# A change to a kernel

A Trainium2 kernel in Tile. Each change is traced through the code before it is run; then its result is given, and at the end why.

## The inputs

From the reference program:

~~~python
D_MODEL = 1024
BATCH = 1
SEQ = 1024
DEPTH = 2
FOX_HEADS = 8
FOX_HEAD_DIM = 64
FOX_WIDTH = FOX_HEADS * FOX_HEAD_DIM
RET_HEADS = 4
RET_HEAD_DIM = 128
RET_WIDTH = RET_HEADS * RET_HEAD_DIM
MIX_WIDTH = FOX_WIDTH + RET_WIDTH
IN_COLS = 3 * FOX_WIDTH + FOX_HEADS + 4 * RET_WIDTH
D_FF = 4 * D_MODEL
Q_BLOCK = 128
RET_CHUNK = 128
ROPE_BASE = 10000.0
LN_EPS = 1e-5
GN_EPS = 1e-5
DEEPNORM_ALPHA = (2 * DEPTH) ** 0.25
DEEPNORM_BETA = (8 * DEPTH) ** -0.25
kernel_name = "fox_retention_hybrid_deepnorm"
SPLITS = [FOX_WIDTH, 2 * FOX_WIDTH, 3 * FOX_WIDTH, 3 * FOX_WIDTH + FOX_HEADS,
          3 * FOX_WIDTH + FOX_HEADS + RET_WIDTH, 3 * FOX_WIDTH + FOX_HEADS + 2 * RET_WIDTH,
          3 * FOX_WIDTH + FOX_HEADS + 3 * RET_WIDTH]
_drawn_inputs = setup_inputs
def setup_inputs(seed: int = 0) -> dict:
    key = jax.random.key(seed)
    ks = jax.random.split(key, 12)
    f32 = jnp.float32
    x = jax.random.normal(ks[0], (BATCH, SEQ, D_MODEL), f32)
    w_in = jax.random.normal(ks[1], (DEPTH, D_MODEL, IN_COLS), f32) * D_MODEL ** -0.5
    col = jnp.arange(IN_COLS)
    is_value = (((col >= SPLITS[1]) & (col < SPLITS[2]))
                | ((col >= SPLITS[5]) & (col < SPLITS[6])))
    w_in = w_in * jnp.where(is_value, DEEPNORM_BETA, 1.0).astype(f32)
    w_out = jax.random.normal(ks[2], (DEPTH, MIX_WIDTH, D_MODEL), f32) * (MIX_WIDTH ** -0.5 * DEEPNORM_BETA)
    w_ff1 = jax.random.normal(ks[3], (DEPTH, D_MODEL, D_FF), f32) * (D_MODEL ** -0.5 * DEEPNORM_BETA)
    w_ff2 = jax.random.normal(ks[4], (DEPTH, D_FF, D_MODEL), f32) * (D_FF ** -0.5 * DEEPNORM_BETA)
    ln1_g = 1.0 + 0.02 * jax.random.normal(ks[5], (DEPTH, D_MODEL), f32)
    ln1_b = 0.02 * jax.random.normal(ks[6], (DEPTH, D_MODEL), f32)
    ln2_g = 1.0 + 0.02 * jax.random.normal(ks[7], (DEPTH, D_MODEL), f32)
    ln2_b = 0.02 * jax.random.normal(ks[8], (DEPTH, D_MODEL), f32)
    b_forget = jax.random.uniform(ks[9], (DEPTH, FOX_HEADS), f32, 1.0, 5.0)
    ret_gn_g = 1.0 + 0.02 * jax.random.normal(ks[10], (DEPTH, RET_HEADS, RET_HEAD_DIM), f32)
    return {"x": x, "w_in": w_in, "w_out": w_out, "w_ff1": w_ff1, "w_ff2": w_ff2,
            "ln1_g": ln1_g, "ln1_b": ln1_b, "ln2_g": ln2_g, "ln2_b": ln2_b,
            "b_forget": b_forget, "ret_gn_g": ret_gn_g}
def setup_inputs(seed=0):
    import zlib
    import numpy as np
    out = dict(_drawn_inputs(seed))
    spreads = {}
    factors = {'ret_gn_g': 8.0}
    for name, (base, spread) in spreads.items():
        noise = np.random.default_rng([zlib.crc32(name.encode()), seed]).standard_normal(out[name].shape)
        drawn = base * np.exp(spread * noise) if base else spread * noise
        out[name] = __import__('jax').numpy.asarray(drawn.astype(out[name].dtype))
    for name, factor in factors.items():
        out[name] = (out[name] * factor).astype(out[name].dtype)
    return out
~~~

## The kernel

This version passes the check below. Parts that the changes do not touch are left out, as marked.

~~~python
from contextlib import ExitStack
import numpy as np
import concourse.bass as bass
import concourse.tile as tile
from concourse import mybir
from concourse._compat import with_exitstack
F32 = mybir.dt.float32
F32R = mybir.dt.float32r
BF16 = mybir.dt.bfloat16
AF = mybir.ActivationFunctionType
ALU = mybir.AluOpType
PSUM = bass.MemoryType.PSUM
DRAM = bass.MemoryType.DRAM
P = 128
S = 1024
D = 1024
L = 2
FH, FD = 8, 64
RH, RD = 4, 128
NT = S // P
C_FQ, C_FK, C_FV = 0, 512, 1024
C_RQ, C_RK, C_RV, C_RG = 1544, 2056, 2568, 3080
ALPHA = (2 * L) ** 0.25
EPS = 1e-5
NEG = -1.0e30
BIG = 3.0e38
NM = 32
PRODUCTS = (1, 6, 2, 7, 5, 4, 3)
E_AHEAD = 4
E_STAGE = 4
E_RING = 6
E_GROUP = 4
E_EARLY = 4
LEAD = 6
TR_LAG = 2
LEAD_ORDER = (0, None, 1, None, 2, None, 3, None, 0, 1, 2, 3, 4, 5, 4, 5)
SPAN = 3.0
HALF_ROOM = 56
ACT_SLOTS = 11
RING = 4
AHEAD = 2
SC_BUFS = 4
PT_BUFS = 3
DEPTH = 2
LAG = 5
FILL = (18, 18, 18, 18, 18, 18, 4, 4)
QK_STEPS = 36
def _consts():
    half = RD // 2
    inv = np.float32(10000.0) ** (-np.arange(half, dtype=np.float32) / np.float32(half))
    ang = np.arange(S, dtype=np.float32)[:, None] * inv.astype(np.float32)[None, :]
    rope = np.stack([np.cos(ang), np.sin(ang)], axis=1).astype(np.float32)
    eye = np.eye(P, dtype=np.float32)
    j, i = np.meshgrid(np.arange(P), np.arange(P), indexing="ij")
    keep = (j <= i).astype(np.float32)
    neg = np.where(i <= j, 0.0, NEG).astype(np.float32)
    tok = np.arange(S, dtype=np.float64)
    gam = 1.0 - 2.0 ** (-5.0 - np.arange(RH, dtype=np.float64))
    gq = gam[None, :] ** (tok[:, None] - S / 2)
    gk = gam[None, :] ** (S / 2 - tok[:, None]) * RD**-0.5
    def cols(g):
        return g.astype(np.float32).reshape(NT, P, RH).transpose(1, 0, 2).reshape(P, NT * RH)
    cst = np.concatenate([eye, keep, keep, neg, cols(gq), cols(gk)], axis=1)
    return np.ascontiguousarray(cst), np.ascontiguousarray(rope)
@with_exitstack
def hybrid_trunk(ctx: ExitStack, tc, x, w_in, w_out, w_ff1, w_ff2, ln1_g, ln1_b, ln2_g, ln2_b,
                 b_forget, ret_gn_g, cst_d, rope_d, out):
    nc = tc.nc
    A, V, G, PE, SP = nc.scalar, nc.vector, nc.gpsimd, nc.tensor, nc.sync
    cp = ctx.enter_context(tc.tile_pool(name="cp", bufs=1))
    sp = ctx.enter_context(tc.tile_pool(name="sp", bufs=1))
    act = ctx.enter_context(tc.tile_pool(name="act", bufs=ACT_SLOTS))
    wp = ctx.enter_context(tc.tile_pool(name="wp", bufs=RING))
    dp = ctx.enter_context(tc.tile_pool(name="dp", bufs=1, space=DRAM))
    ps_mm = ctx.enter_context(tc.tile_pool(name="psmm", bufs=2, space=PSUM))
    ps_qk = ctx.enter_context(tc.tile_pool(name="psqk", bufs=2, space=PSUM))
    ps_tr = ctx.enter_context(tc.tile_pool(name="pstr", bufs=2, space=PSUM))
    ps_pv = ctx.enter_context(tc.tile_pool(name="pspv", bufs=2, space=PSUM))
    cst = cp.tile([P, 576], F32, tag="cst", name="cst")
    SP.dma_start(cst, cst_d)
    ident = cst[:, 0:128]
    keep2 = cst[:, 128:384]
    gq = cst[:, 512:544]
    gk = cst[:, 544:576]
    ibf = cp.tile([P, P], BF16, tag="ibf", name="ibf")
    V.tensor_copy(ibf, ident)
    mbf = cp.tile([P, P], BF16, tag="mbf", name="mbf")
    V.tensor_copy(mbf, cst[:, 384:512])
    half = cp.tile([P, HALF_ROOM], F32, tag="half", name="half")[:, 0:2]
    V.memset(half, -0.5)
    def small(shape, tag, bufs=2):
        return sp.tile(shape, F32, tag=tag, name=nm(tag), bufs=bufs)
    q_d = dp.tile([FH, 2, FD, S], F32R, tag="q_d", name="q_d")
    k_d = dp.tile([FH, 2, FD, S], F32R, tag="k_d", name="k_d")
    v_d = dp.tile([S, FH, 2, FD], F32R, tag="v_d", name="v_d")
    c_d = dp.tile([FH, S], F32, tag="c_d", name="c_d")
    r_d = dp.tile([S, RH * RD], F32, tag="r_d", name="r_d")
    x_d = dp.tile([S, D], F32, tag="x_d", name="x_d")
    x1_d = dp.tile([S, D], F32, tag="x1_d", name="x1_d")
    h_d = [dp.tile([P, 7, 512], F32, tag=f"h_d{j}", name=f"h_d{j}") for j in range(NM // 2)]
    t_d = [dp.tile([P, 4, 512], F32, tag=f"t_d{j}", name=f"t_d{j}") for j in range(NM // 2)]
    uid = [0]
    def nm(s):
        uid[0] += 1
        return f"{s}_{uid[0]}"
    rot = [0]
    def bank():
        rot[0] += 1
        if rot[0] % 2:
            return ps_mm.tile([P, 512], F32, tag="mm", name=nm("mm"))
        return ps_qk.tile([P, 512], F32, tag="qk", name=nm("qk"))
    def banks(n):
        pools = ((ps_tr, "tr"), (ps_pv, "pv")) if n % 2 == 0 else ((ps_mm, "mm"), (ps_qk, "qk"))
        return [q.tile([P, 512], F32, tag=t, name=nm(t)) for q, t in pools for _ in range(2)]
    waiting = []
    def defer(n, fn):
        waiting.append([n, fn])
    def tick():
        now = []
        for it in waiting:
            it[0] -= 1
            if it[0] <= 0:
                now.append(it)
        for it in now:
            waiting.remove(it)
        for it in now:
            it[1]()
    def settle():
        while waiting:
            tick()
    def split(hi, lo, src, scale=1.0):
        if scale == 1.0:
            A.copy(hi, src)
            V.tensor_tensor(lo, src, hi.bitcast(F32), op=ALU.subtract)
        else:
            A.mul(hi, src, scale)
            V.scalar_tensor_tensor(lo, src, scale, hi.bitcast(F32), op0=ALU.mult, op1=ALU.subtract)
    specs, order, ends = {}, [], []
    def spec(key, ap):
        specs[key] = ap
        order.append(key)
    for l in range(L):
        wi = w_in[l].rearrange("(k p) c -> p k c", p=P)
        wo = w_out[l].rearrange("(k p) c -> p k c", p=P)
        def block(name, c0, n):
            for g in range(2):
                spec((l, name, g), wi[:, 4 * g : 4 * g + 4, c0 : c0 + n])
        block("va", C_FV, 256)
        block("vb", C_FV + 256, 264)
        for r in range(2):
            for name, c0 in (("rq", C_RQ), ("rk", C_RK), ("rg", C_RG), ("rv", C_RV)):
                block((name, r), c0 + 256 * r, 256)
        for p in range(FH // 2):
            for name, c0 in (("fq", C_FQ), ("fk", C_FK)):
                spec((l, name, p), wi[:, :, c0 + 128 * p : c0 + 128 * p + 128])
        for ch in range(2):
            for c in (4, 6, 0, 2):
                spec((l, "wo", ch, c), wo[:, c : c + 2, 512 * ch : 512 * ch + 512])
        ends.append(len(order))
    place = {k: n for n, k in enumerate(order)}
    loaded, emitted, odd_home = {}, [0], [None]
    def load_next(after=None):
        key = order[emitted[0]]
        emitted[0] += 1
        src = specs[key]
        _, kk, cc = src.shape
        odd = key[1] == "vb"
        home, two = (odd_home[0], 1) if odd else (wp, 2)
        tags = ("vst", f"vhi{key[2]}", f"vlo{key[2]}") if odd else ("wst", "whi", "wlo")
        st = home.tile([P, kk, cc], F32, tag=tags[0], name=nm(tags[0]), bufs=two)
        if after is not None:
            V.tensor_copy(st[0:1, 0, 0:1], after)
        SP.dma_start(st, src)
        hi = home.tile([P, kk, cc], F32R, tag=tags[1], name=nm(tags[1]))
        lo = home.tile([P, kk, cc], F32R, tag=tags[2], name=nm(tags[2]))
        split(hi, lo, st)
        loaded[key] = (hi, lo)
    def weight(*key):
        while emitted[0] < min(ends[key[0]], place[key] + 1 + AHEAD):
            load_next()
        return loaded.pop(key)
    def mm3(ps, lhs, rhs, ks, first=True, last=True):
        n = len(ks)
        for i, k in enumerate(ks):
            for j, (a, b) in enumerate(((1, 0), (0, 1), (0, 0))):
                PE.matmul(ps, lhs(a, k), rhs(b, k), start=first and i == 0 and j == 0,
                          stop=last and i == n - 1 and j == 2)
    class Tokens:
        def __init__(self, pool, tag):
            self.t = {}
            self.pool, self.tag = pool, tag
        def tile(self, part, g, h):
            key = (part, g, h)
            if key not in self.t:
                self.t[key] = self.pool.tile([P, 4, 512], F32R, tag=self.tag, name=nm(self.tag))
            return self.t[key]
        def at(self, part, k, t0, n):
            t = self.t[(part, k // 4, t0 // 512)]
            return t[:, k % 4, t0 % 512 : t0 % 512 + n]
    def transpose_in(dst, src, tt, groups=2, banks_of=None):
        for g in range(groups):
            if banks_of is None:
                tr = ps_tr.tile([P, 4, P], F32, tag="tr", name=nm("tr"))
            else:
                tr = banks_of().rearrange("p (a b) -> p a b", b=P)
            for j in range(4):
                PE.transpose(tr[:, j, :], src[:, (4 * g + j) * P : (4 * g + j + 1) * P], ident)
            o = (tt % 4) * P
            split(dst.tile(0, g, tt // 4)[:, :, o : o + P], dst.tile(1, g, tt // 4)[:, :, o : o + P], tr)
    def transpose_half(srcs, scale, bias, dst):
        for kk in range(4):
            for k in (kk, kk + 4):
                tr = ps_tr.tile([P, 4, P], F32, tag="tr", name=nm("tr"))
                for i, src in enumerate(srcs):
                    PE.transpose(tr[:, i, :], src[:, k * P : (k + 1) * P], ident)
                A.activation(dst[k // 4][:, kk, :], tr.rearrange("p a b -> p (a b)"), AF.Identity,
                             bias=bias[:, k : k + 1], scale=scale[:, k : k + 1])
            yield kk
    def rstd_of(mv, n):
        sd = small([P, 2], "sd")[:, 0:n]
        G.tensor_scalar(sd, mv[:, :, 1], EPS, 1.0, op0=ALU.add, op1=ALU.mult)
        rs = small([P, 2], "rs")[:, 0:n]
        G.tensor_tensor(rs, sd, half[:, 0:n], op=ALU.pow)
        nb = small([P, 2], "nb")[:, 0:n]
        V.scalar_tensor_tensor(nb, mv[:, :, 0], -1.0, rs, op0=ALU.mult, op1=ALU.mult)
        return rs, nb
    def layernorm(z, st, g, b):
        mv = small([P, 1, 2], "mv")
        V.bn_aggr(mv[:, 0, :], st)
        V.scalar_tensor_tensor(z, z, mv[:, 0, 0:1], g, op0=ALU.subtract, op1=ALU.mult)
        sd = small([P, 2], "sd")[:, 0:1]
        G.tensor_scalar(sd, mv[:, :, 1], EPS, 1.0, op0=ALU.add, op1=ALU.mult)
        rs = small([P, 2], "rs")[:, 0:1]
        G.tensor_tensor(rs, sd, half[:, 0:1], op=ALU.pow)
        V.scalar_tensor_tensor(z, z, rs, b, op0=ALU.mult, op1=ALU.add)
    def layernorm_halves(z, st, g, b, dst):
# ... lines 237 to 248 left out
    def rows(ap, n):
        return ap.partition_broadcast(n)
    def project_values(l, xT, pool, prepare, z):
        wv = [weight(l, "va", g) for g in range(2)]
        def store(ps, t0, nt, h0):
            vt = pool.tile([P, nt, 4, 2, FD], F32R, tag="vt", name=nm("vt"), bufs=2)
            src = ps.rearrange("p (a b d) -> p a b d", b=2, d=FD)
            v4 = vt.rearrange("p t (a b) s d -> p (t a) (b s) d", b=2)
            split(v4[:, :, 0:4:3, :], v4[:, :, 1:3, :], src)
            dst = v_d[t0 * P : (t0 + nt) * P, h0 : h0 + 4, :, :]
            SP.dma_start(dst.rearrange("(t p) h s d -> p t (h s d)", p=P).bitcast(F32),
                         vt.rearrange("p t h s d -> p t (h s d)").bitcast(F32))
# ... lines 261 to 276 left out
    def forget_sums(z, pool):
        zf = z.rearrange("p t h -> p (t h)")
        n = NT * FH
        def t(name):
            return pool.tile([P, n], F32, tag=name, name=nm(name), bufs=1)
        na, e, u, d, ru, ln, sp = (t(s) for s in ("f_na", "f_e", "f_u", "f_d", "f_ru", "f_ln", "f_sp"))
# ... lines 283 to 290 left out
        V.scalar_tensor_tensor(sp, zf, 0.0, ln, op0=ALU.min, op1=ALU.subtract)
        ones = pool.tile([FH, 512], F32, tag="ones", name=nm("ones"), bufs=1)
        V.memset(ones, 1.0)
        sums = pool.tile([FH, S], F32, tag="f_c", name=nm("f_c"), bufs=1)
        def finish():
            for g in range(2):
                tr = ps_tr.tile([FH, 512], F32, tag="tr", name=nm("tr"))
                for j in range(4):
                    tt = 4 * g + j
                    PE.transpose(tr[:, j * P : (j + 1) * P], sp[:, tt * FH : (tt + 1) * FH], ident)
                V.tensor_tensor_scan(sums[:, 512 * g : 512 * g + 512], ones, tr,
                                     0.0 if g == 0 else sums[:, 511:512], op0=ALU.mult, op1=ALU.subtract)
            SP.dma_start(c_d, sums)
        defer(2, finish)
    def retention(l, r, xT, pool, cos, sin, gn, steps):
        def project(name):
            w = [weight(l, (name, r), g) for g in range(2)]
            for tp in range(NT // 2):
                ps = bank()
                for j in range(2):
                    mm3(ps[:, 256 * j : 256 * j + 256], lambda a, k: xT.at(a, k, (2 * tp + j) * P, P),
                        lambda b, k: w[k // 4][b][:, k % 4, :], range(8))
                yield tp, ps
                tick()
                steps[0] += 1
                if steps[0] % 2 == 0:
                    weight_sums(l, steps[0] // 2 - 1, ps)
        def rotate(name, gt, natural):
            trans = []
            def turn(nat):
                tr = ps_tr.tile([P, 2, 2, P], F32, tag="tr", name=nm("tr"))
                for h in range(2):
                    for j in range(2):
                        PE.transpose(tr[:, h, j, :], nat[:, j, h].rearrange("p a d -> p (a d)"), ident)
                tq = pool.tile([P, 2, 2, P], F32, tag="t" + name, name=nm("t" + name), bufs=4)
                A.copy(tq, tr)
                trans.append(tq)
            for tp, ps in project(name):
                p4 = ps.rearrange("p (t h a d) -> p t h a d", t=2, h=2, a=2)
                ra = pool.tile([P, 2, 2, 2, 64], F32, tag="ra", name=nm("ra"), bufs=2)
                rb = pool.tile([P, 2, 2, 2, 64], F32, tag="rb", name=nm("rb"), bufs=2)
# ... lines 332 to 339 left out
                nat = pool.tile([P, 2, 2, 2, 64], F32, tag="n" + name, name=nm("n" + name), bufs=4 if natural is not None else 2)
# ... lines 341 to 351 left out
        for tp, ps in project("rg"):
            gt = pool.tile([P, 2, 256], F32, tag="gt", name=nm("gt"), bufs=4)
# ... lines 354 to 358 left out
        def scores(tp, j, vt):
            tt = 2 * tp + j
            pa = ps_tr.tile([P, 512], F32, tag="tr", name=nm("tr"))
            for h in range(2):
                PE.matmul(pa[:, h * P : h * P + P], kT[tp][:, h, j, :], qT[tp][:, h, j, :], start=True, stop=True)
            if tt < NT - 1:
                for h in range(2):
                    PE.matmul(pa[:, 256 + h * P : 256 + h * P + P], kn[tp][:, j, h].rearrange("p a d -> p (a d)"),
                              vt[:, j, h, :], start=True, stop=True)
            inner = pool.tile([P, 256], F32, tag="inner", name=nm("inner"), bufs=2)
            V.tensor_tensor(inner, pa[:, 0:256], keep2, op=ALU.mult)
            if tt < NT - 1:
                states[tt + 1] = pool.tile([P, 256], F32, tag="state", name=nm("state"), bufs=3)
# ... lines 372 to 376 left out
        def outputs(tp, j, vt, inner):
            tt = 2 * tp + j
            po = ps_pv.tile([P, 512], F32, tag="pv", name=nm("pv"))
            for h in range(2):
                hs = slice(h * P, h * P + P)
                PE.matmul(po[:, hs], inner[:, hs], vt[:, j, h, :], start=True, stop=tt == 0)
                if tt > 0:
                    PE.matmul(po[:, hs], qT[tp][:, h, j, :], states[tt][:, hs], start=False, stop=True)
            st = small([P, 2, 6], "rst")
            mv = small([P, 2, 2], "rmv")
# ... lines 387 to 390 left out
            on = pool.tile([P, 256], F32, tag="on", name=nm("on"), bufs=2)
# ... lines 392 to 396 left out
        def core(tp, vt):
            inner = [scores(tp, j, vt) for j in range(2)]
            defer(1, lambda: [outputs(tp, j, vt, inner[j]) for j in range(2)])
        for tp, ps in project("rv"):
            vt = pool.tile([P, 2, 2, P], F32, tag="rvt", name=nm("rvt"), bufs=3)
            A.copy(vt.rearrange("p a b c -> p (a b c)"), ps)
            defer(2, lambda tp=tp, vt=vt: core(tp, vt))
    def project_qk(l, p, xT, pool=None):
        for name, dst, scale in (("fq", q_d, FD**-0.5), ("fk", k_d, 1.0)):
            w = weight(l, name, p)
            for hf in range(2):
                ps = ps_mm.tile([P, 512], F32, tag="mm", name=nm("mm"))
# ... lines 409 to 411 left out
                if pool is not None and hf == 1:
                    ev = pool.tile([P, 2, 512], F32R, tag="ev2", name=nm("ev"), bufs=1)
                else:
                    ev = wp.tile([P, 2, 512], F32R, tag="ev", name=nm("ev"), bufs=1)
# ... lines 416 to 421 left out
    def ret_transposes(mr, pool):
        for tt in range(NT):
            t = pool.tile([P, RH * RD], F32, tag="rl", name=nm("rl"), bufs=1)
            SP.dma_start(t, r_d[tt * P : tt * P + P, :])
            transpose_in(mr, t, tt, groups=1)
            yield
    def attention(pool, mixes, fill, need, take):
        pv, heads, sums, rels, pvq = {}, {}, {}, {}, []
        def load(h):
            qs = pool.tile([P, S], F32R, tag="qs", name=nm("qs"), bufs=2)
            SP.dma_start(qs.bitcast(F32), q_d[h].rearrange("s d n -> (s d) n").bitcast(F32))
            ks = []
            for part in range(2):
                kt = pool.tile([P, S], F32R, tag=f"ks{part}", name=nm("ks"), bufs=2)
                for a in range(2):
                    SP.dma_start(kt[64 * a : 64 * a + 64].bitcast(F32), k_d[h, part].bitcast(F32))
                ks.append(kt)
            vp = pool.tile([P, NT, P], F32R, tag="vp", name=nm("vp"), bufs=2)
            SP.dma_start(vp.bitcast(F32), v_d[:, h].rearrange("(t p) s d -> p t (s d)", p=P).bitcast(F32))
            heads[h] = (qs, ks, vp)
        def load_bias(h):
            ncb = pool.tile([P, S], F32, tag="ncb", name=nm("ncb"), bufs=1)
            SP.dma_start(ncb, rows(c_d[h], P))
            ref = small([P, 4], "ref")
            G.tensor_scalar(ref, ncb.rearrange("p (a b) -> p a b", b=256)[:, :, 0], -1.0, 1.0, op0=ALU.mult, op1=ALU.mult)
            sums[h] = (ncb, ref)
        def bias(h, qq):
            ncb, ref = sums[h]
            n = 256 * (qq + 1)
            rel = pool.tile([P, n], F32, tag=f"rel{qq}", name=nm("rel"), bufs=1)
            G.tensor_scalar(rel[:, 0:n], ncb[:, 0:n], ref[:, qq : qq + 1], 1.0, op0=ALU.add, op1=ALU.mult)
            rels[(h, qq)] = rel
        def front(h, qq, probs):
            qs, ks, _ = heads[h]
            n = 256 * (qq + 1)
            rel = rels.pop((h, qq))
            for rb in (2 * qq, 2 * qq + 1):
                ne = (rb + 1) * P
                sc = pool.tile([P, n], F32, tag=f"sc{qq}", name=nm("sc"), bufs=2)
                mx = None
                nw = max(ne, 256)
                cw = 512 if nw <= 512 or nw % 256 == 0 else nw // 2
                for c0 in range(0, nw, cw):
                    w = min(cw, nw - c0)
                    we = min(w, ne - c0)
                    ps = ps_qk.tile([P, 512], F32, tag="qk", name=nm("qk"))
                    last = c0 + w == nw
                    for part in range(2):
                        PE.matmul(ps[:, 0:w], qs[:, rb * P : rb * P + P], ks[part][:, c0 : c0 + w],
                                  start=part == 0, stop=part == 1 and not last)
                    if last:
                        o = rb * P - c0
                        PE.matmul(ps[:, o : o + P], ibf, mbf, start=False, stop=True)
                    m2 = small([P, 1], "mx", 6)
                    V.tensor_tensor_reduce(out=sc[:, c0 : c0 + we], in0=ps[:, 0:we], in1=rel[:, c0 : c0 + we], scale=-1.0,
                                           scalar=BIG if mx is None else mx, op0=ALU.add, op1=ALU.min, accum_out=m2)
                    mx = m2
                    if not last:
                        yield
                sm = small([P, 1], "sm", 4)
                A.activation(sc[:, 0:ne], sc[:, 0:ne], AF.Exp, bias=mx, scale=-1.0, accum_out=sm)
                ri = small([P, 1], "ri", 4)
                V.reciprocal(ri, sm)
                G.tensor_scalar(sc[:, 0:ne], sc[:, 0:ne], ri, 1.0, op0=ALU.mult, op1=ALU.mult)
                probs.append(sc)
                yield
        def back(h, qq, probs):
            for jp in range(qq + 1):
                diag = jp == qq
                tr = ps_tr.tile([P, 4, P], F32, tag="tr", name=nm("tr"))
                js = (2 * jp + 1, 2 * jp) if diag else (2 * jp, 2 * jp + 1)
                for i, j in enumerate(js):
                    for rb in range(2):
                        if diag and i == 0 and rb == 0:
                            continue
                        PE.transpose(tr[:, 2 * i + rb, :], probs[rb][:, j * P : j * P + P], ident)
                pt = [pool.tile([P, 4, P], F32R, tag=f"pt{a}", name=nm("pt"), bufs=PT_BUFS) for a in range(2)]
                f = 1 if diag else 0
                if diag:
                    for a in range(2):
                        G.memset(pt[a][:, 0, :].bitcast(F32), 0.0)
                split(pt[0][:, f:4, :], pt[1][:, f:4, :], tr[:, f:4, :])
                pvq.append((h, qq, jp, js, pt))
                yield
                if len(pvq) > LAG:
                    values(*pvq.pop(0))
                    yield
        def values(h, qq, jp, js, pt):
            p, e = h // 2, h % 2
            diag = jp == qq
            hq = qq // 2
            if (h, hq) not in pv:
                pv[(h, hq)] = ps_pv.tile([P, 512], F32, tag="pv", name=nm("pv"))
            ob = pv[(h, hq)]
            vp = heads[h][2]
            for i, j in enumerate(js):
                for b in range(2):
                    PE.matmul(ob[:, (qq % 2) * 256 : (qq % 2) * 256 + 256], vp[:, j, :], pt[b][:, 2 * i : 2 * i + 2, :],
                              start=qq % 2 == 0 and jp == 0 and i == 0 and b == 0,
                              stop=qq % 2 == 1 and diag and i == 1 and b == 1)
            if qq % 2 == 1 and diag:
                if p not in mixes:
                    mixes[p] = act.tile([P, 2, S], F32R, tag="act", name=nm("mix"))
                m = mixes[p]
                own = slice(64 * e, 64 * e + 64)
                oth = slice(64 - 64 * e, 128 - 64 * e)
                hs = slice(512 * hq, 512 * hq + 512)
                ot = pool.tile([P, 512], F32, tag="ot", name=nm("ot"), bufs=1)
                A.copy(ot[own], ob[oth])
                V.tensor_tensor(ot[own], ot[own], ob[own], op=ALU.add)
                split(m[own, 0, hs], m[own, 1, hs], ot[own])
        steps = [(h, qq) for h in range(FH) for qq in range(4)]
        def merge(gens):
            counts = [n for n, _ in gens]
            done = [0] * len(gens)
            live = [n > 0 for n in counts]
            while any(live):
                i = min((i for i in range(len(gens)) if live[i]), key=lambda i: (done[i] + 0.5) / counts[i] * (SPAN if i == 1 else 1.0))
                done[i] += 1
                if next(gens[i][1], gens) is gens:
                    live[i] = False
        def fronts(st, probs):
            h, qq = st
            return (2 * (1 + qq // 2), front(h, qq, probs))
        probs = {st: [] for st in steps}
        load(0)
        load_bias(0)
        for j in range(DEPTH + 1):
            bias(*steps[j])
        for j in range(DEPTH):
            merge([fronts(steps[j], probs[steps[j]])])
        for i, st in enumerate(steps):
            h, qq = st
            n = fill(h, qq)
            if h + 1 < FH:
                if qq == 0:
                    if h % 2 == 1:
                        need((h + 1) // 2)
                    load(h + 1)
                if qq == 3 - DEPTH:
                    load_bias(h + 1)
            gens = [(2 * (qq + 1), back(h, qq, probs[st]))]
            if i + DEPTH < len(steps):
                nx = steps[i + DEPTH]
                gens.append(fronts(nx, probs[nx]))
            if n:
                gens.append((n, take(n)))
            merge(gens)
            if i + DEPTH + 1 < len(steps):
                bias(*steps[i + DEPTH + 1])
        while pvq:
            values(*pvq.pop(0))
    def layer(l, xT, nxt):
        src = x if l == 0 else x_d
        with tc.tile_pool(name=f"p1_{l}", bufs=1, reuse_waits="tile") as pool:
            cos = pool.tile([P, NT, 64], F32, tag="cos", name=nm("cos"))
            sin = pool.tile([P, NT, 64], F32, tag="sin", name=nm("sin"))
            rp = rope_d.rearrange("(t p) s d -> p t s d", p=P)
            gn = pool.tile([P, RH * RD], F32, tag="gn", name=nm("gn"))
            staged = {}
            def fetch(tp):
                xs = act.tile([P, 2, D], F32, tag="act", name=nm("xs"))
                for j in range(2):
                    SP.dma_start(xs[:, j, :], x[(2 * tp + j) * P : (2 * tp + j + 1) * P, :])
                staged[tp] = xs
            def prepare(tp):
                if l == 0 and tp < NT // 2:
                    for j in range(2):
                        transpose_in(xT, staged[tp][:, j, :], 2 * tp + j)
            if l == 0:
                fetch(0)
                load_next()
                load_next()
                for tp in range(1, NT // 2):
                    fetch(tp)
                prepare(0)
            SP.dma_start(cos, rp[:, :, 0, :])
            SP.dma_start(sin, rp[:, :, 1, :])
            SP.dma_start(gn, rows(ret_gn_g[l].rearrange("h d -> (h d)"), P))
            z = pool.tile([P, NT, FH], F32, tag="z", name=nm("z"), bufs=1)
            with tc.tile_pool(name=f"p1v_{l}", bufs=1, reuse_waits="tile") as odd_home[0]:
                project_values(l, xT, pool, prepare, z)
            with tc.tile_pool(name=f"p1r_{l}", bufs=1, reuse_waits="tile") as part:
                forget_sums(z, part)
                steps = [0]
                for r in range(2):
                    retention(l, r, xT, part, cos, sin, gn, steps)
                for _ in project_qk(l, 0, xT):
                    pass
                settle()
        mix = {}
        mr = Tokens(act, "act")
        with tc.tile_pool(name=f"p2_{l}", bufs=1, reuse_waits="tile") as pool:
            def rest():
                for p in range(1, FH // 2):
                    yield from project_qk(l, p, xT, pool)
                yield from ret_transposes(mr, pool)
            work = rest()
            done = [0, 0.0]
            def fill(h, qq):
                done[1] += FILL[h] * (qq + 1) / 10
                return max(0, int(done[1]) - done[0])
            def take(n):
                for _ in range(n):
                    done[0] += 1
                    next(work, None)
                    yield
            def need(p):
                while done[0] < QK_STEPS * p:
                    done[0] += 1
                    next(work, None)
            attention(pool, mix, fill, need, take)
            for _ in work:
                pass
        def mixed(part, c, t0, n):
            if c < 4:
                return mix[c][:, part, t0 : t0 + n]
            return mr.at(part, c - 4, t0, n)
        right = {}
        def wide(name):
            return act.tile([P, 4, 512], F32R, tag="act", name=nm(name))
        with tc.tile_pool(name=f"p3_{l}", bufs=1, reuse_waits="tile") as outer:
            for p in (1, 2):
                right[p] = [outer.tile([P, 4, 512], F32R, tag=f"x{p}{part}", name=nm("xop")) for part in range(2)]
            raw = {}
            with tc.tile_pool(name=f"p3a_{l}", bufs=1, reuse_waits="tile") as pool:
                acc = []
                for tt in range(NT):
                    if tt < 6:
                        a = pool.tile([P, D], F32, tag=f"acc{tt}", name=nm("acc"))
                    else:
                        if tt == 6:
                            pair = act.tile([P, 2, D], F32, tag="act", name=nm("acc"))
                        a = pair[:, tt - 6, :]
                    SP.dma_start(a, src[tt * P : (tt + 1) * P, :])
                    acc.append(a)
                gT = small([P, 8], "gT", 1)
                bT = small([P, 8], "bT", 1)
                SP.dma_start(gT, ln1_g[l].rearrange("(k p) -> p k", p=P))
                SP.dma_start(bT, ln1_b[l].rearrange("(k p) -> p k", p=P))
                stats = small([P, NT, 2, 6], "stats", 1)
                def turn(hf):
                    for g in range(2):
                        raw[(g, hf)] = act.tile([P, 4, 512], F32, tag="act", name=nm("xraw"))
                    return transpose_half([acc[4 * hf + i] for i in range(4)], gT, bT, [raw[(g, hf)] for g in range(2)])
                def first_half():
                    for kk in turn(0):
                        if kk % 2 == 1:
                            c2 = slice(kk - 1, kk + 1)
                            for g, p in enumerate((1, 2)):
                                split(right[p][0][:, c2], right[p][1][:, c2], raw[(g, 0)][:, c2])
                def done(tt, ch, ps):
                    zz = acc[tt][:, 512 * ch : 512 * ch + 512]
                    V.scalar_tensor_tensor(zz, zz, ALPHA, ps, op0=ALU.mult, op1=ALU.add)
                    V.bn_stats(stats[:, tt, ch, :], zz)
                def norm(tt):
                    mv = small([P, 1, 2], "mv")
                    V.bn_aggr(mv[:, 0, :], stats[:, tt])
                    rs, nb = rstd_of(mv, 1)
                    A.activation(acc[tt], acc[tt], AF.Identity, bias=nb, scale=rs)
                    A.dma_start(x1_d[tt * P : (tt + 1) * P, :], acc[tt])
                    if tt == 3:
                        defer(2, first_half)
                ps = banks(1) + banks(0)
                order_c = (4, 6, 0, 2)
                for c in order_c:
                    w = weight(l, "wo", 0, c)
                    for tt in range(NT):
                        mm3(ps[tt], lambda a, k: mixed(a, k, tt * P, P), lambda b, k: w[b][:, k - c, :], (c, c + 1),
                            c == order_c[0], c == order_c[-1])
                        if c == order_c[-1]:
                            done(tt, 0, ps[tt])
                w = {c: weight(l, "wo", 1, c) for c in order_c}
                for tt in range(NT):
                    ps = bank()
                    for c in order_c:
                        mm3(ps, lambda a, k: mixed(a, k, tt * P, P), lambda b, k: w[c][b][:, k - c, :], (c, c + 1),
                            c == order_c[0], c == order_c[-1])
                    done(tt, 1, ps)
                    norm(tt)
                    tick()
                settle()
                begin, main = feed_forward_in(l, raw, right, outer)
                begin(turn(1))
            with tc.tile_pool(name=f"p4_{l}", bufs=1, reuse_waits="tile") as pool:
                operands = Operands(l)
                main(pool, operands)
        with tc.tile_pool(name=f"p5_{l}", bufs=1, reuse_waits="tile") as operands.pool:
            feed_forward_out(l, operands, nxt)
    def feed_forward_in(l, raw, right, outer):
        w1 = w_ff1[l].rearrange("(k p) c -> p k c", p=P)
        NJ = NM // 2
        def wide(name):
            return act.tile([P, 4, 512], F32R, tag="act", name=nm(name))
        def low(n):
            return (wp.tile([P, 4 * n, P], F32R, tag="whi", name=nm("whi")),
                    wp.tile([P, 4 * n, P], F32R, tag="wlo", name=nm("wlo")))
        def lead_weights(j):
            st = wp.tile([P, 8, P], F32, tag="wst", name=nm("wst"), bufs=2)
            SP.dma_start(st, w1[:, :, 256 * j : 256 * j + P])
            hi, lo = low(2)
            split(hi, lo, st)
            return {1: (hi[:, 0:4], lo[:, 0:4]), 2: (hi[:, 4:8], lo[:, 4:8])}
        def pair_weights(j, ops):
            st = []
            for g in range(2):
                t = wp.tile([P, 4, 256], F32, tag="wst", name=nm("wst"), bufs=2)
                SP.dma_start(t, w1[:, 4 * g : 4 * g + 4, 256 * j : 256 * j + 256])
                st.append(t)
            a11, a21, a12, a22 = (t[:, :, P * m : P * m + P] for t in st for m in range(2))
            if 1 not in ops:
                hi, lo = low(2)
                for g, a in enumerate((a11, a12)):
                    split(hi[:, 4 * g : 4 * g + 4], lo[:, 4 * g : 4 * g + 4], a)
                    ops[g + 1] = (hi[:, 4 * g : 4 * g + 4], lo[:, 4 * g : 4 * g + 4])
            s = act.tile([P, 4, 4, P], F32, tag="act", name=nm("ws"))
            V.tensor_tensor(s[:, 2], a21, a22, op=ALU.add)
            V.tensor_tensor(s[:, 0], s[:, 2], a11, op=ALU.subtract)
            V.tensor_tensor(s[:, 1], a11, a21, op=ALU.subtract)
            V.tensor_tensor(s[:, 3], a12, s[:, 0], op=ALU.subtract)
            for g, names in enumerate(((6, 7), (5, 3))):
                hi, lo = low(2)
                split(hi, lo, s[:, 2 * g : 2 * g + 2].rearrange("p a b c -> p (a b) c"))
                for i, n in enumerate(names):
                    ops[n] = (hi[:, 4 * i : 4 * i + 4], lo[:, 4 * i : 4 * i + 4])
            hi, lo = low(1)
            split(hi, lo, a22)
            ops[4] = (hi, lo)
            return ops
        def product(p, ps, ops, first, last):
            for k in range(4):
                for n, (a, b) in enumerate(((1, 0), (0, 1), (0, 0))):
                    PE.matmul(ps, ops[p][a][:, k, :], right[p][b][:, k, :], start=first and k == 0 and n == 0,
                              stop=last and k == 3 and n == 2, skip_group_check=True)
        def square(dst):
            A.activation(dst, dst, AF.Relu)
            A.activation(dst, dst, AF.Square)
        def piece(tag, bufs):
            return (outer if tag in ("c11", "s1") else pools[0]).tile([P, 512], F32, tag=tag, name=nm(tag), bufs=bufs)
        def corner(ps):
            c11 = piece("c11", LEAD)
            A.activation(c11, ps, AF.Relu)
            A.activation(c11, c11, AF.Square)
            return c11
        def lead(j):
            ops = lead_weights(j)
            yield
            ps = bank()
            product(1, ps, ops, True, True)
            s1 = piece("s1", LEAD)
            A.copy(s1, ps)
            yield
            product(2, ps, ops, False, True)
            begun[j] = (s1, corner(ps))
            yield
        def sums(half):
            c = slice(2 * half, 2 * half + 2)
            b11, b12, b21, b22 = (raw[k][:, c] for k in ((0, 0), (0, 1), (1, 0), (1, 1)))
            V.tensor_tensor(b11, b12, b11, op=ALU.subtract)
            V.tensor_tensor(b12, b22, b12, op=ALU.subtract)
            def part(p, src):
                split(right[p][0][:, c], right[p][1][:, c], src)
            part(3, b22)
            part(7, b12)
            part(5, b11)
            V.tensor_tensor(b11, b22, b11, op=ALU.subtract)
            part(6, b11)
            V.tensor_tensor(b21, b21, b11, op=ALU.subtract)
            part(4, b21)
        begun, ready, pools = {}, {}, []
        def begin(turning):
            leads = [lead(j) for j in range(LEAD)]
            next(leads[0])
            next(leads[1])
            with tc.manual_schedule(engines={mybir.EngineType.PE}):
                for n, what in enumerate(LEAD_ORDER):
                    if n + 2 < LEAD:
                        next(leads[n + 2])
                    if what is None:
                        kk = next(turning)
                        if kk == 1:
                            for p in (3, 7, 5, 6, 4):
                                right[p] = [wide("xop") for _ in range(2)]
                            sums(0)
                        if kk == 3:
                            sums(1)
                    else:
                        next(leads[what])
            ready[0] = pair_weights(0, {1: None, 2: None})
        def main(j, pool, operands):
            ops = ready.pop(j)
            if j + 1 < NJ:
                ready[j + 1] = pair_weights(j + 1, {1: None, 2: None} if j + 1 < LEAD else {})
            rest = pool.tile([P, 3, 512], F32, tag="rest", name=nm("rest"), bufs=2)
            c12, c22, c21 = (rest[:, i, :] for i in range(3))
            ps = banks(j)
            if j in begun:
                s1, c11 = begun.pop(j)
            else:
                product(1, ps[0], ops, True, True)
                s1 = piece("s1", LEAD)
                A.copy(s1, ps[0])
# ... lines 824 to 843 left out
            t = pool.tile([P, 4, 512], F32, tag="hs", name=nm("hs"))
# ... lines 845 to 851 left out
        def rest_of(pool, operands):
            pools.append(pool)
            for j in range(NJ):
                main(j, pool, operands)
        return begin, rest_of
    def weight_sums(l, j, after):
        w2 = w_ff2[l].rearrange("(j m p) d -> j p m d", m=2, p=P)
        wr = act.tile([P, 2, D], F32, tag="act", name=nm("wr"))
        V.tensor_copy(wr[0:1, 0, 0:1], after[0:1, 0:1])
        SP.dma_start(wr, w2[j])
        t = act.tile([P, 4, 512], F32, tag="act", name=nm("ts"))
        b11, b12, b21, b22 = (wr[:, m, 512 * h : 512 * h + 512] for m in range(2) for h in range(2))
        V.tensor_tensor(t[:, 0, :], b12, b11, op=ALU.subtract)
        V.tensor_tensor(t[:, 2, :], b22, b12, op=ALU.subtract)
        V.tensor_tensor(t[:, 1, :], b22, t[:, 0, :], op=ALU.subtract)
        V.tensor_tensor(t[:, 3, :], b21, t[:, 1, :], op=ALU.subtract)
        SP.dma_start(t_d[j], t)
    class Operands:
        def __init__(self, l):
            w2 = w_ff2[l].rearrange("(j m p) (h d) -> j p m h d", m=2, p=P, h=2)
            self.left = {1: 0, 2: 1, 4: 2, 5: 3, 6: 4, 7: 5, 3: 6}
            self.right = {1: lambda j: w2[j][:, 0, 0], 2: lambda j: w2[j][:, 1, 0], 3: lambda j: w2[j][:, 1, 1],
                          4: lambda j: t_d[j][:, 3], 5: lambda j: t_d[j][:, 0], 6: lambda j: t_d[j][:, 1],
                          7: lambda j: t_d[j][:, 2]}
            self.todo = [(p, j) for p in PRODUCTS for j in range(NM // 2)]
            self.ready, self.sent, self.pool = {}, 0, None
        def ahead(self, n):
            while self.sent < min(len(self.todo), n):
                p, j = self.todo[self.sent]
                early = self.sent < 2 * E_EARLY
                if early and self.sent % 4 < 2:
                    st = wp.tile([P, 2, 512], F32, tag="wst", name=nm("est"), bufs=2)
                elif early:
                    if self.sent % 2 == 0:
                        self.two = act.tile([P, 4, 512], F32, tag="act", name=nm("est"))
                    st = self.two[:, 2 * (self.sent % 2) : 2 * (self.sent % 2) + 2, :]
                else:
                    st = self.pool.tile([P, 2, 512], F32, tag="est", name=nm("est"), bufs=E_STAGE)
                SP.dma_start(st[:, 0, :], h_d[j][:, self.left[p], :])
                SP.dma_start(st[:, 1, :], self.right[p](j))
                if self.sent < E_EARLY:
                    both = act.tile([P, 4, 512], F32R, tag="act", name=nm("eboth"))
                    hi, lo = both[:, 0:2, :], both[:, 2:4, :]
                elif early:
                    hi = wp.tile([P, 2, 512], F32R, tag="whi", name=nm("ehi"))
                    lo = wp.tile([P, 2, 512], F32R, tag="wlo", name=nm("elo"))
                else:
                    hi = self.pool.tile([P, 2, 512], F32R, tag="ehi", name=nm("ehi"), bufs=E_RING)
                    lo = self.pool.tile([P, 2, 512], F32R, tag="elo", name=nm("elo"), bufs=E_RING)
                split(hi, lo, st)
                self.ready[(p, j)] = (hi, lo)
                self.sent += 1
        def take(self, p, j):
            self.ahead(self.todo.index((p, j)) + 1 + E_AHEAD)
            return self.ready.pop((p, j))
    def feed_forward_out(l, operands, nxt):
        NJ = NM // 2
        keep = operands.pool
        def affine(gd, bd, after):
            g = keep.tile([P, D], F32, tag="lg", name=nm("lg"))
            b = keep.tile([P, D], F32, tag="lb", name=nm("lb"))
            for t in (g, b):
                V.tensor_copy(t[0:1, 0:1], after)
            SP.dma_start(g, rows(gd[l], P))
            SP.dma_start(b, rows(bd[l], P))
            return g, b
# ... lines 918 to 920 left out
        def residual(tp, after):
# ... lines 922 to 924 left out
            if tp == 2:
                a = keep.tile([P, 2, D], F32, tag="acc", name=nm("acc"))
            else:
                a = act.tile([P, 2, D], F32, tag="act", name=nm("acc"))
# ... lines 929 to 939 left out
        def triple(ps, i, ops, first, last):
            for n, (x_, y) in enumerate(((1, 0), (0, 1), (0, 0))):
                PE.matmul(ps, ops[x_][:, 0, i * P : i * P + P], ops[y][:, 1, :], start=first and n == 0,
                          stop=last and n == 2, skip_group_check=True)
        def product(p, ps, first, last, done):
            group = E_GROUP if p == PRODUCTS[-1] else 1
            for j0 in range(0, NJ, group):
                ops = [operands.take(p, j) for j in range(j0, j0 + group)]
                for j in range(j0, j0 + group):
                    if (p, j) in hooks:
# ... lines 950 to 957 left out
        def z(half, i, dh):
            tt = i if half == 2 else i + 4
            return acc[tt // 2][:, tt % 2, 512 * dh : 512 * dh + 512], tt
        def big(name):
            return act.tile([P, 4, 512], F32, tag="act", name=nm(name))
        def scaled_plus(zz, other):
            V.scalar_tensor_tensor(zz, zz, ALPHA, other, op0=ALU.mult, op1=ALU.add)
# ... lines 965 to 993 left out
        def add(half, dh, ps):
            def go(i):
                zz, _ = z(half, i, dh)
                V.tensor_tensor(zz, zz, ps[i], op=ALU.add)
                if dh == (0 if half == 2 else 1):
                    tt = z(half, i, dh)[1]
                    if half == 2:
                        defer(1 + 2 * i, lambda: finish(tt))
                    else:
                        finish(tt)
            return go
# ... lines 1005 to 1014 left out
_INS = ['x', 'w_in', 'w_out', 'w_ff1', 'w_ff2', 'ln1_g', 'ln1_b', 'ln2_g', 'ln2_b', 'b_forget', 'ret_gn_g']
def kernel(**inputs):
# ... lines 1017 to 1020 left out
    def put(name, a):
        arrays[name] = a
        args.append(nc.dram_tensor(name, a.shape, mybir.dt.from_np(a.dtype), kind="ExternalInput").ap())
# ... lines 1024 to 1029 left out
    args.append(nc.dram_tensor("out_0_dram", (S, D), F32, kind="ExternalOutput").ap())
    with tile.TileContext(nc, schedule_with_timeline_sim=True) as tc:
        hybrid_trunk(tc, *args)
    r = _run(nc, [arrays], core_ids=[0])
    return r.results[0]["out_0_dram"].reshape(1, S, D)
~~~

## The check

Each version is built for the chip and then run in the instruction-level simulator with its race detector on. The run must end, and the outputs must be finite and agree with the reference within bounds. A version can fail by a data race, a semaphore race, a deadlock, NaN or inf, wrong values, a read of memory that it has not written, or a refusal by the build. The simulator fills memory that was never written with NaN and refuses most reads of bytes that still belong to an earlier tile. Tile gives a tile its slot at its first write; tiles of one tag take their slots in the order in which the code first writes them, while other ready work may be reordered; a deadlock over slots is found when the kernel is built.

## Change 1, to the kernel above

~~~diff
--- before.py
+++ after.py
@@ -42,8 +42,8 @@
 SC_BUFS = 4
 PT_BUFS = 3
 DEPTH = 2
-LAG = 5
-FILL = (18, 18, 18, 18, 18, 18, 4, 4)
+LAG = 2
+FILL = (36, 18, 18, 18, 18, 3, 3, 3)
 QK_STEPS = 36
 def _consts():
     half = RD // 2
@@ -630,7 +630,8 @@
                 while done[0] < QK_STEPS * p:
                     done[0] += 1
                     next(work, None)
-            attention(pool, mix, fill, need, take)
+            with tc.manual_schedule(engines={mybir.EngineType.PE}):
+                attention(pool, mix, fill, need, take)
             for _ in work:
                 pass
         def mixed(part, c, t0, n):
~~~

### Trace

1. The diff, in order.
   - `LAG` 5 → 2: length of `pvq`. It touches tags `pt0`/`pt1` (3 slots each), `vp`, `pv` and the act slots of `mixes`.
   - `FILL` → (36,18,18,18,18,3,3,3): how many `work` steps enter each head. It touches `mm`, `ev`, `ev2`, `whi`/`wlo`, `rl`, `tr`, act.
   - `attention(...)` now runs under `manual_schedule` for PE, so its PE instructions keep code order. No shape, bank or index changes.

2. Fill arithmetic. A head adds FILL·(1+2+3+4)/10 = FILL. After each head the cumulative counts are 36, 54, 72, 90, 108, 111, 114, 117. By `QK_STEPS` the work is 3·36 = 108 projection steps plus 8 in `ret_transposes`, 116 in all. Step 117 meets `next(work, None)`, which is harmless. The old total was 108+8 = 116, which agrees.

3. Could `load(h+1)` read `q_d` before its projection is written? `need` is called at h=1, 3, 5 with p=1, 2, 3, requiring 36, 72, 108. The counts before those heads are 36, 72, 108. If float rounding leaves one short, `while done[0] < QK_STEPS * p` makes it up. Part of `project_qk` is left out, so the 36 yields rest on the constant. The DRAM tiles are tracked, so write and read are ordered.

4. In-order PE turns any slot whose release is later in code than its next claim into a possible cycle. Start with `pt`. Under LAG=5, six entries could be queued on 3 slots, and only reordering saved that. Now pt_0, pt_1, pt_2 are written, the length is 3 > 2, and `values(pt_0)` is emitted; pt_3 is then written. A middle trip begins with 2 queued, appends a third, and pops before the next allocation. The queue carries across steps with at most 2 entries, so 3 slots fit exactly, the diagonal `G.memset` first write included.

5. `vp` has 2 slots. `load(h+1)` opens step (h,0) while `pvq` still holds (h-1,3) jp=2 and jp=3. Does its DMA block PE? Step (h,0) pops jp=2; step (h,1) pops jp=3 on its first block. The first PE reader of `vp(h+1)` is a value product of head h+1, much later. The PE work between is `front(h,2)`, `front(h,3)`, back blocks and projections, none reading `vp(h+1)`. Weight loads share SP, but SP is outside the manual set, so ready loads may go ahead of the DMA lacking a slot. No cycle follows.

6. `qs` and `ks`: at (h,0) the fronts of head h-1 are all emitted, the last at (h-1,1), so those slots are free in code order. `ncb`: `load_bias(h+1)` runs at qq=1, after `bias(h,3)` at the end of (h,0). `rel{qq}`: `bias(i+3)` follows `front(i+2)`; its previous user was `front(i-1)`. `sc{qq}`: the front for i+2 replaces tiles whose transposes were in back i-2.

7. PSUM under in-order PE. `qk`: each chunk is read by `tensor_tensor_reduce` before the next tile. `tr`: each group is followed by its `split`, in both `back` and `transpose_in`; the pt slots those splits need come from earlier values (step 4). `pv`: values run in queue order, so (h,0) ends with `A.copy` and the add before (h,1) starts. In each of these the freeing read precedes the next claim. The `mm` evacuation is in left-out lines; the printed loop claims one tile per `hf`.

8. Act slots, 11. `xT` holds 8 (2 parts, 2 groups, 2 halves). `mixes` 0, 1, 2 are first written in heads 0, 2, 4: 8+3 = 11. `mr` tiles need a freed `xT` slot and start at work step 109, reached only in head 5. By then every `xT` reader is earlier in code. mix[2] is written after values (4,1), inside head 4, so it does not follow `mr`. mix[3] and the 4 `mr` tiles then take 5 of the 8 released.

9. Weight ring: `weight` loads through place+2, so 3 live tiles in 4 slots; the fourth belongs to a product already emitted. Heading toward `wo`, the same count holds.

10. Numerics: the accumulation into `ob` keeps its start on the first product of each (h,hq), since `pvq` is FIFO. Other matmuls interleaved on PE go to other banks, and two live tiles never share one. The zero-region clear is confined to one bank, per the Trainium skill's PSUM page, so the open group keeps its bits.

11. Weighing. Deadlock is the only fault the manual order makes likely, and LAG=2 fits PT_BUFS=3 exactly. The riskiest access is the `vp(h+1)` DMA issued before the last reads of `vp(h-1)`; `if len(pvq) > LAG: values(*pvq.pop(0))` emits those reads with no PE dependence on the new tile. No race, stale read or space growth was found. The forecast is a pass.

Verdict before the run: it passes the check (chance of passing: 88 in 100).

### Result

The version passed the check.

## Why change 1 passed

A near version deadlocked:

~~~text
DeadlockException: Deadlock detected!
Tile gT_3384_17960 (needed by I-17962, InstDMACopy from kernel.py::661) is waiting for a slot of tag 'gT' of pool 'sp' (bufs=1); all of that tag's slots are held by gT_1280_6405.
Tile bT_3385_17961 (needed by I-17963, InstDMACopy from kernel.py::662) is waiting for a slot of tag 'bT' of pool 'sp' (bufs=1); all of that tag's slots are held by bT_1281_6406.
Tile vp_605_4098 (needed by I-4099, InstDMACopy from kernel.py::440) is waiting for a slot of tag 'vp' of pool 'p2_0' (bufs=2); all of that tag's slots are held by vp_470_3638, vp_499_3706.
[cut]
~~~

From that version to this one:

~~~diff
--- before.py
+++ after.py
@@ -43,5 +43,5 @@
 PT_BUFS = 3
 DEPTH = 2
-LAG = 5
+LAG = 2
 FILL = (36, 18, 18, 18, 18, 3, 3, 3)
 QK_STEPS = 36
~~~

It could most easily have broken in the slots of `pt0` and `pt1`, `PT_BUFS = 3` each, once PE keeps code order. `back` appends a block, then runs `if len(pvq) > LAG: values(*pvq.pop(0))`. With `LAG = 2` the third block's append is followed by the values of block 1, so block 4 gets its slots from matmuls that stand earlier on PE.

With `LAG = 5` the first values follow block 6, which is (0,2) `jp` 2. The `split` of block 4 waits for a `pt` slot, which values of block 1 free. The transposes of block 6 need the `tr` slot of block 4 (2 slots in `ps_tr`), which that `split` frees. PE must issue those transposes before the values, so the cycle closes in head 0. The kernel before the change had the same `LAG = 5` but no manual order, so the values could move ahead.

The near version's message names `vp_605_4098` waiting on `vp_470_3638` and `vp_499_3706`. These are likely heads 2, 0 and 1: the head 0 values never run, so its `vp` stays held. The `gT` and `bT` waits are likely further downstream. The printed lines name no `pt` tile, so that link comes from the code. The deciding rule, first writes in code order plus a fixed PE order, comes from the check's text and the code.

On a chip. No chip run of this version is shown, and a pass in the simulator leaves that open.

The trace in hindsight. Step 4 decided it: "pops before the next allocation" holds with at most 3 queued blocks on 3 slots, and its remark that "only reordering saved that" under `LAG = 5` is borne out by the near version. Step 4 does not follow the `tr` slots, which complete the cycle under `LAG = 5`; step 7 ties them to the `pt` slots for the new version. Step 11 ranks the `vp(h+1)` load as riskiest; that is the tile in the near message, but likely a follower of the stuck values. Step 3 rests partly on left-out `project_qk` lines for its 36 yields, and step 7 leaves the `mm` evacuation to left-out lines. The pass settles, for the simulator, the doubts on `vp`, act slots and the new `FILL`.

To carry over. When PE is put under `manual_schedule`, check that a software queue emits its oldest consumer before the producers behind it need that consumer's slot, following the wait through the PSUM tag as well (here `LAG`, `PT_BUFS` and the 2 `tr` slots).
